# A change to a kernel

A Trainium2 kernel in raw Bass. Each change is traced through the code before it is run; then its result is given, and at the end why.

## The inputs

From the reference program:

~~~python
D_MODEL = 1024
BATCH = 1
SEQ = 1024
DEPTH = 1
HEAD_DIM = 64
N_Q_HEADS = 8
N_KV_HEADS = 2
GROUP = N_Q_HEADS // N_KV_HEADS
ATTN_WIDTH = N_Q_HEADS * HEAD_DIM
KV_WIDTH = N_KV_HEADS * HEAD_DIM
WINDOW = 128
BLOCK = 128
ROPE_THETA = 10000.0
LRU_WIDTH = D_MODEL // 2
LRU_HEADS = 8
LRU_BLOCK = LRU_WIDTH // LRU_HEADS
LRU_C = 8.0
CONV_WIDTH = 4
N_EXPERTS = 32
TOP_K = 4
D_EXPERT = D_MODEL
SWIGLU_LIMIT = 7.0
SWIGLU_ALPHA = 1.702
MOE_CHUNK = 128
NORM_EPS = 1e-6
NEG_INF = -1e30
IN_SPLITS = (ATTN_WIDTH, KV_WIDTH, KV_WIDTH, LRU_WIDTH, LRU_WIDTH, D_MODEL, D_MODEL)
IN_WIDTH = sum(IN_SPLITS)
kernel_name = "hybrid_swa_sink_rglru_moe_block"
_drawn_inputs = setup_inputs
def setup_inputs(seed: int = 0) -> dict:
    key = jax.random.key(seed)
    ks = jax.random.split(key, 24)
    f32 = jnp.float32
    nrm = lambda k, shape, scale: jax.random.normal(k, shape, f32) * scale
    a0 = jax.random.uniform(ks[9], (DEPTH, LRU_WIDTH), f32, 0.9, 0.999)
    s0 = a0 ** (1.0 / LRU_C)
    lru_lambda = jnp.log(s0) - jnp.log1p(-s0)
    return {
        "x": nrm(ks[0], (BATCH, SEQ, D_MODEL), 1.0),
        "positions": jnp.broadcast_to(jnp.arange(SEQ, dtype=jnp.int32), (BATCH, SEQ)),
        "norm_mix_g": 1.0 + nrm(ks[1], (DEPTH, D_MODEL), 0.02),
        "w_in": nrm(ks[2], (DEPTH, D_MODEL, IN_WIDTH), D_MODEL ** -0.5),
        "conv_w": nrm(ks[3], (DEPTH, CONV_WIDTH, LRU_WIDTH), CONV_WIDTH ** -0.5),
        "conv_b": nrm(ks[4], (DEPTH, LRU_WIDTH), 0.01),
        "w_rg": nrm(ks[5], (DEPTH, LRU_HEADS, LRU_BLOCK, LRU_BLOCK), LRU_BLOCK ** -0.5),
        "b_rg": nrm(ks[6], (DEPTH, LRU_WIDTH), 0.01),
        "w_ig": nrm(ks[7], (DEPTH, LRU_HEADS, LRU_BLOCK, LRU_BLOCK), LRU_BLOCK ** -0.5),
        "b_ig": nrm(ks[8], (DEPTH, LRU_WIDTH), 0.01),
        "lru_lambda": lru_lambda,
        "attn_sinks": nrm(ks[10], (DEPTH, N_Q_HEADS), 0.5),
        "w_attn_o": nrm(ks[11], (DEPTH, ATTN_WIDTH, D_MODEL), ATTN_WIDTH ** -0.5),
        "w_lru_o": nrm(ks[12], (DEPTH, LRU_WIDTH, D_MODEL), LRU_WIDTH ** -0.5),
        "w_out": nrm(ks[13], (DEPTH, D_MODEL, D_MODEL), D_MODEL ** -0.5),
        "norm_ffn_g": 1.0 + nrm(ks[14], (DEPTH, D_MODEL), 0.02),
        "w_router": nrm(ks[15], (DEPTH, D_MODEL, N_EXPERTS), D_MODEL ** -0.5),
        "b_router": nrm(ks[16], (DEPTH, N_EXPERTS), 0.01),
        "w_gate_up": nrm(ks[17], (DEPTH, N_EXPERTS, D_MODEL, 2 * D_EXPERT), D_MODEL ** -0.5),
        "b_gate_up": nrm(ks[18], (DEPTH, N_EXPERTS, 2 * D_EXPERT), 0.01),
        "w_down": nrm(ks[19], (DEPTH, N_EXPERTS, D_EXPERT, D_MODEL), D_EXPERT ** -0.5),
        "b_down": nrm(ks[20], (DEPTH, N_EXPERTS, D_MODEL), 0.01),
        "norm_final_g": 1.0 + nrm(ks[21], (D_MODEL,), 0.02),
    }
def setup_inputs(seed=0):
    import zlib
    import numpy as np
    out = dict(_drawn_inputs(seed))
    spreads = {}
    factors = {'b_rg': 22.093,
     'b_ig': 7.015,
     'attn_sinks': 8.0,
     'b_gate_up': 8.0,
     'b_down': 8.0,
     'norm_final_g': 7.556}
    for name, (base, spread) in spreads.items():
        noise = np.random.default_rng([zlib.crc32(name.encode()), seed]).standard_normal(out[name].shape)
        drawn = base * np.exp(spread * noise) if base else spread * noise
        out[name] = __import__('jax').numpy.asarray(drawn.astype(out[name].dtype))
    for name, factor in factors.items():
        out[name] = (out[name] * factor).astype(out[name].dtype)
    return out
~~~

## The kernel

This version passes the check below. Parts that the changes do not touch are left out, as marked.

~~~python
import concourse.bass as bass
from concourse import mybir
from contextlib import ExitStack
import math
SEQ, D = 1024, 1024
P = 128
NT = SEQ // P
KD = D // P
HALF = 512
N_Q, N_KV, HD = 8, 2, 64
GROUP = N_Q // N_KV
QW, KVW, LW = N_Q * HD, N_KV * HD, D // 2
LM = LW // P
CONV = 4
NE, TOPK = 32, 4
MAXS = 2 * NE
NJ = MAXS + 2
NU = 6
SLOTS = 8
TAIL = 32
QUART = P // TAIL
QC = D // QUART
UNIT = KD * HALF
SHIFT = 4
SUBS = 24
NBUF = 4
# ... lines 27 to 38 left out
NEG_INF = -1e30
# ... lines 40 to 46 left out
def hybrid_decoder_block(nc, x, positions, norm_mix_g, w_in, conv_w, conv_b, w_rg, b_rg, w_ig, b_ig,
# ... lines 48 to 52 left out
    ds = bass.ds
# ... lines 54 to 68 left out
    with ctx:
        def sb(name, shape, dt=f32):
            return ctx.enter_context(nc.sbuf_tensor(name, shape, dt))
        def sem(name):
            return ctx.enter_context(nc.semaphore(name))
        f32r = mybir.dt.float32r
        def sub_unit(n):
# ... lines 76 to 81 stand in the diff
        ring = sb("ring", [P, SLOTS * UNIT])
        at_s = next_base()
        region_s = sb("region_s", [P, LM * SEQ])
        at_a = next_base()
        region_a = sb("region_a", [P, A_COLS])
        at_m = next_base()
        region_m = sb("region_m", [P, LM * (SEQ + 3) + LM * SEQ])
        def over(name, shape, base, col):
            return nc.alloc_sbuf_tensor_at(name, shape, f32r, offset=base + 4 * col)
# ... lines 91 to 94 left out
        def half_slot(n, count=1):
            return ring[:, n * UNIT // 2:(n + count) * UNIT // 2]
# ... lines 97 to 113 left out
        wo_sb = [unit_view(half_slot(8, 2), KD), unit_view(half_slot(10, 2), KD)]
        mask_first = sb("mask_first", [P, 2 * P])[:]
        xin = unit_view(region_m[:, 0:NT * D], NT)
        xr = unit_view(region_m[:, 0:LM * (SEQ + 3)], LM)
        xc = unit_view(region_m[:, LM * (SEQ + 3):LM * (SEQ + 3) + LM * SEQ], LM)
        merged = unit_view(region_m[:, 0:KD * SEQ], KD)
        rows_g = region_m[:, 0:D]
        yrow = [region_m[:, D:2 * D], region_m[:, 3 * D:4 * D]]
# ... lines 122 to 131 stand in the diff
        at = [0]
        def take(n):
            at[0] += n
# ... lines 135 to 147 left out
        squares, ang, turn = region_a[:, 0:D], unit_view(region_a[:, D:D + NT * 32], NT), unit_view(region_a[:, D + NT * 32:D + 2 * NT * 32], NT)
        a2 = prob[0].rearrange("p h k -> p (h k)")
        at[0] = 0
        sgate = [[take(HALF) for _ in range(2)] for _ in range(2)]
        def pieces(name, count, width):
            col = at[0]
            take(count * width)
            return [over(f"{name}{n}", [P, width], at_a, col + n * width)[:] for n in range(count)]
# ... lines 156 to 162 stand in the diff
        m_lo = over("m_lo", [P, KD, SEQ], at_m, 0)
        at[0] = 0
        xb = [take(D), take(D)]
        h2 = [take(D), take(D)]
        h2T, gffn = take(D), take(D)
        logit = take(NT * NE).rearrange("p (t e) -> p t e", t=NT)
# ... lines 169 to 210 left out
        freq = sb("freq", [P, HD // 2])
        convw, convb = sb("convw", [P, CONV, LM]), sb("convb", [P, LM])
        brg, big, lam = sb("brg", [P, LM]), sb("big", [P, LM]), sb("lam", [P, LM])
        clam = sb("clam", [P, 6, LM])
        sink = sb("sink", [P, N_Q])
        ssq, rms, rinv = sb("ssq", [P, 3, NT]), sb("rms", [P, 3, NT]), sb("rinv", [P, 3, NT])
        mx, negm, sume, esink, rden = (sb(n, [P, N_Q]) for n in ("mx", "negm", "sume", "esink", "rden"))
        step_table = sb("step_table", [P, NJ], i32)
        ends = sb("ends", [P, 1], i32)
# ... lines 220 to 226 stand in the diff
            return psum[:, n * HALF:(n + count) * HALF]
        rows_tile_in = [sem(f"rows_tile_in{t}") for t in range(NT)]
        gmix_in, consts_in, small_built = sem("gmix_in"), sem("consts_in"), sem("small_built")
        ident_built, eps_built = sem("ident_built"), sem("eps_built")
        ssq_done, rms_done, rinv_done, xn_done, xT_done, hT_hi_done, hT_lo_done = (
            sem(n) for n in ("ssq_done", "rms_done", "rinv_done", "xn_done", "xT_done", "hT_hi_done", "hT_lo_done"))
        in_hi_done, in_lo_done = sem("in_hi_done"), sem("in_lo_done")
        wxr_in, wyr_in, wq_in, wkv_in, wao_in, wlo_in = (
            sem(n) for n in ("wxr_in", "wyr_in", "wq_in", "wkv_in", "wao_in", "wlo_in"))
        gates_in = [sem(f"gates_in{j}") for j in range(2)]
        wo_in = [sem(f"wo_in{j}") for j in range(2)]
        bd_in, sin_in, sin_done, clam_exp, clam_done = (sem(n) for n in ("bd_in", "sin_in", "sin_done", "clam_exp", "clam_done"))
        branch_mm, branch_out = sem("branch_mm"), sem("branch_out")
        conv_done, ix_done, expa_done, om_done, sqrt_done, scan_done, gelu_done, lru_done = (
            sem(n) for n in ("conv_done", "ix_done", "expa_done", "om_done", "sqrt_done", "scan_done", "gelu_done", "lru_done"))
        q_mm, kv_mm, rope_q_done, rope_k_done, v_done, qkT_mm, qkT_done = (
            sem(n) for n in ("q_mm", "kv_mm", "rope_q_done", "rope_k_done", "v_done", "qkT_mm", "qkT_done"))
        score_mm, score_read, negm_done, exp_done, prob_done = (
            sem(n) for n in ("score_mm", "score_read", "negm_done", "exp_done", "prob_done"))
        pT_mm, pT_done, pv_mm, oT_done = (sem(n) for n in ("pT_mm", "pT_done", "pv_mm", "oT_done"))
        gate_mm, sgate_done, merged_done = (sem(n) for n in ("gate_mm", "sgate_done", "merged_done"))
        gate_hi, gate_lo, o_hi_done, o_lo_done, ow_hi_done, o_mm = (
            sem(n) for n in ("gate_hi", "gate_lo", "o_hi_done", "o_lo_done", "ow_hi_done", "o_mm"))
        wo_hi_done, wo_lo_done, m_hi_done, m_lo_done = (sem(n) for n in ("wo_hi_done", "wo_lo_done", "m_hi_done", "m_lo_done"))
        columns_done, columns_mm = sem("columns_done"), sem("columns_mm")
        bias_in, bias_done, filled = sem("bias_in"), sem("bias_done"), sem("filled")
        wo_mm, x2_done, h2_done, h2T_mm, h2T_done, logit_mm, logit_done = (
            sem(n) for n in ("wo_mm", "x2_done", "h2_done", "h2T_mm", "h2T_done", "logit_mm", "logit_done"))
        xb_in, acc_out, h2_out = ([sem(f"{n}{q}") for q in range(2)] for n in ("xb_in", "acc_out", "h2_out"))
        gffn_in = sem("gffn_in")
        gexp_in, gexp_done, mask_done, rank_mm, slot_done, entry_built, scattered, count_mm, table_done = (
# ... lines 258 to 264 stand in the diff
        rows_in, trows_in = sem("rows_in"), sem("trows_in")
        hi_done, lo_done, sub_mm, rows_lo_done, act_lo_done = (
            sem(n) for n in ("hi_done", "lo_done", "sub_mm", "rows_lo_done", "act_lo_done"))
        sel_ready, gsig_done, glu_step, act_done, actT_mm, actT_done, y_done, added = (
            sem(n) for n in ("sel_ready", "gsig_done", "glu_step", "act_done", "actT_mm", "actT_done", "y_done", "added"))
        trowsT_mm, trowsT_done, tgate_mm, tup_mm, tgsig_done, tglu_step, tact_done, tactT_mm, tactT_done, tdown_mm, ty_done, tadded = (
            sem(n) for n in ("trowsT_mm", "trowsT_done", "tgate_mm", "tup_mm", "tgsig_done", "tglu_step", "tact_done",
                             "tactT_mm", "tactT_done", "tdown_mm", "ty_done", "tadded"))
        fin_done, stored = sem("fin_done"), sem("stored")
        dve_step, pool_step, reg_seen = sem("dve_step"), sem("pool_step"), sem("reg_seen")
# ... lines 275 to 281 left out
        def wait_reg(eng, signal, value):
            eng.wait_ge(signal, value)
            eng.sem_inc(reg_seen)
# ... lines 285 to 288 left out
        def _(sp):
# ... lines 290 to 308 left out
            with nc.allow_non_contiguous_dma("small vectors, one element per partition"):
                for dst, src in loads:
                    sp.dma_start(dst, src).then_inc(consts_in, 16)
# ... lines 312 to 331 left out
            sp.dma_start(wo_sb[0], w_out_v[:, :, 0:HALF]).then_inc(wo_in[0], 16)
            sp.wait_ge(gate_mm, KD * KD)
            sp.dma_start(wo_sb[1], w_out_v[:, :, HALF:D]).then_inc(wo_in[1], 16)
            sp.wait_ge(o_mm, 16 * KD)
            def unit(i, e):
# ... lines 337 to 340 left out
                sp.dma_start(wu[i], s_).then_inc(w_arrived[i], 16)
# ... lines 342 to 354 left out
                unit(i, 0)
            sp.wait_ge(table_done, 1)
            with sp.Fori(0, MAXS) as j:
# ... lines 358 to 364 stand in the diff
                            wait_reg(sp, tdown_mm, before + tail + 1)
                        unit(i, e_next)
                sp.nop()
            total = sp.value_load(ends[0:1, 0:1], min_val=1, max_val=MAXS)
# ... lines 369 to 375 stand in the diff
            for t in range(NT):
                sp.wait_ge(fin_done, t + 1)
                sp.dma_start(out_t[t], fin[t]).then_inc(stored, 16)
            sp.wait_ge(stored, 16 * NT)
        @block.tensor
        def _(pe):
            mm = nc.tensor.matmul
# ... lines 383 to 395 left out
            def branch(n):
# ... lines 397 to 400 left out
                if kind in ("r", "i"):
                    if kind == "r" and th == 0:
                        pe.wait_ge(conv_done, m + 1)
                    mm(bank(4 + n % 4), bd[:, "ri".index(kind), m, :], xc[:, m, toks], start=True, stop=True).then_inc(branch_mm, 1)
                    return
                hi, lo = {"x": (wxr_hi, wxr_lo), "y": (wyr_hi, wyr_lo)}[kind]
# ... lines 407 to 457 left out
            def scores(b):
# ... lines 459 to 464 left out
                for h in range(GROUP):
                    for at_, width, slot_ in keys:
                        for g in range(N_KV):
                            rows = slice(64 * g, 64 * g + 64)
# ... lines 469 to 500 left out
            def gate_piece(n):
                j, k = n // KD, n % KD
                first, final = k == 0, k == KD - 1
                hi, lo = g_hi[n % 2], g_lo[j % 2][:, k, :]
# ... lines 505 to 634 left out
            pe.sem_inc(sub_mm, NBUF)
            pe.sem_inc(tgate_mm)
            pe.sem_inc(tup_mm)
            pe.sem_inc(tdown_mm)
# ... lines 639 to 642 left out
            for q in range(4):
                last = tr(bank(0)[0:1, q * P:(q + 1) * P], tab_c[:, q:q + 1], ident[:])
            last.then_inc(columns_mm, 1)
# ... lines 646 to 658 stand in the diff
                        hi, lo = (rows_hi, rows_lo) if i < 4 else (act_hi, act_lo)
                        pe.wait_ge(hi_done, j * SUBS + n + 1)
# ... lines 661 to 685 stand in the diff
                            half = ACT_T.index(n)
                            pe.wait_ge(act_done, j * 2 + half + 1)
# ... lines 688 to 695 stand in the diff
                                for k in range(KD):
                                    last = tr(bank(7)[:, k * TAIL:(k + 1) * TAIL], rows_tg[0:TAIL, k * P:(k + 1) * P], ident[0:TAIL, 0:TAIL])
# ... lines 698 to 708 stand in the diff
                        if n == NEXT_ROWS_AT:
                            with pe.If(more > 0):
                                wait_reg(pe, rows_in, j * 16 + 32)
                                rows_turn()
                        if n == TAIL_ACT_AT:
                            with pe.If(tail > 0):
                                wait_reg(pe, tact_done, before + 1)
# ... lines 716 to 721 stand in the diff
                        acts_of = lambda k: actT_tail[:, (k % 2) * P + TAIL * (k // 2):(k % 2) * P + TAIL * (k // 2 + 1)]
                        tail_product(bank(3)[:, QC:2 * QC], (4, 5), acts_of).then_inc(tdown_mm, 1)
                    pe.nop()
        @block.scalar
        def _(act):
# ... lines 727 to 729 left out
            def square(t):
# ... lines 731 to 733 left out
                act.activation(rms[:, 0, t:t + 1], ssq[:, 0, t:t + 1], ACT.Sqrt, bias=eps[:], scale=1.0 / D).then_inc(rms_done, 1)
# ... lines 735 to 738 left out
            def in_high(dst, src, arrived):
                act.wait_ge(arrived, 16)
                for k in range(KD):
                    act.activation(dst[:, k, :], src[:, k, :], ACT.Copy, scale=gmix[:, k:k + 1]).then_inc(in_hi_done, 1)
            def branch_copy(n):
                kind, m, th = BRANCH[n]
                act.wait_ge(branch_mm, n + 1)
                if kind in ("r", "i"):
                    dst = xr[:, m, 3 + th * HALF:3 + (th + 1) * HALF] if kind == "r" else igate[:, m, th * HALF:(th + 1) * HALF]
                    act.activation(dst, bank(4 + n % 4), ACT.Sigmoid, bias=(brg if kind == "r" else big)[:, m:m + 1]).then_inc(branch_out, 1)
                else:
                    dst = xr[:, m, 3 + th * HALF:3 + (th + 1) * HALF] if kind == "x" else lruT[:, m, th * HALF:(th + 1) * HALF]
                    act.activation(dst, bank(4 + n % 4), ACT.Copy).then_inc(branch_out, 1)
# ... lines 752 to 931 left out
            for t in range(NT):
# ... lines 933 to 938 left out
                act.activation(rms[:, 1, t:t + 1], ssq[:, 1, t:t + 1], ACT.Sqrt, bias=eps[:], scale=1.0 / D).then_inc(rms_done, 1)
# ... lines 940 to 950 left out
            def high(n, j):
                i, k0 = sub_unit(n)
                if k0 == 0:
                    wait_reg(act, w_arrived[i], j * 16 + 16)
                act.wait_ge(sub_mm, j * SUBS + n + 1)
                act.activation(w_hi[:, n % NBUF, :], place[i][:, k0 * HALF:(k0 + 2) * HALF], ACT.Copy).then_inc(hi_done, 1)
# ... lines 957 to 959 left out
            for n in range(NBUF):
# ... lines 961 to 964 left out
            total = act.value_load(ends[0:1, 0:1], min_val=1, max_val=MAXS)
            with act.Fori(0, MAXS // 2) as pair:
                for u in range(2):
                    j = pair * 2 + u
# ... lines 969 to 981 stand in the diff
                            high(n, j)
                            if n == 8:
                                sigmoid(0)
# ... lines 985 to 988 left out
                            if n == 17:
                                with act.If(tail > 0):
                                    wait_reg(act, trowsT_mm, before + 1)
                                    act.activation(rowsT_tail, bank(7)[:, 0:KD * TAIL], ACT.Copy).then_inc(trowsT_done, 1)
                            if n == 19:
                                with act.If(tail > 0):
                                    wait_reg(act, tgate_mm, before + 2)
                                    act.activation(tail_sig, bank(1)[:, 0:QC], ACT.Sigmoid, scale=ALPHA).then_inc(tgsig_done, 1)
                            if n == 20:
                                actT_out(1)
                        with act.If(tail > 0):
                            wait_reg(act, tactT_mm, before + 1)
# ... lines 1001 to 1013 left out
                        with act.If(tail > 0):
                            wait_reg(act, tdown_mm, before + 2)
                            wait_reg(act, tadded, before * 16 + 16)
# ... lines 1017 to 1019 left out
            for t in range(NT):
# ... lines 1021 to 1023 left out
                act.activation(rms[:, 2, t:t + 1], ssq[:, 2, t:t + 1], ACT.Sqrt, bias=eps[:], scale=1.0 / D).then_inc(rms_done, 1)
        @block.gpsimd
        def _(pool):
            g = nc.gpsimd
            steps = [0]
            def then(ins):
                steps[0] += 1
                ins.then_inc(pool_step, 1)
                pool.wait_ge(pool_step, steps[0])
# ... lines 1033 to 1042 left out
            for m_ in (mask[:], mask_first):
# ... lines 1044 to 1046 left out
                ins = g.affine_select(out=m_, in_=m_, compare_op=ALU.is_ge, fill=NEG_INF, base=-1,
# ... lines 1048 to 1050 left out
                else:
                    ins.then_inc(small_built, 1)
# ... lines 1053 to 1057 left out
                            pattern=[[1, P]], channel_multiplier=-1).then_inc(small_built, 1)
            for dst, pattern, mult in ((iota_e, [[1, NE]], 0), (iota_p, [[0, 1]], 1),
                                       (iota_t, [[P, NT]], 0)):
                g.iota(dst[:], pattern=pattern, base=0, channel_multiplier=mult,
# ... lines 1062 to 1069 stand in the diff
            then(g.memset(fill[:, :, 0:1], FAR))
            then(g.memset(fill[:, :, 2:3], FAR * QUART))
            tab_rows = slot_tab[0:NE * SEQ].rearrange("(n p r) w -> n p r w", p=P, r=FILL)
            for n in range(NE * SEQ // (P * FILL)):
                g.dma_start(tab_rows[n], fill[:]).then_inc(filled, 16)
            for m in range(LM):
# ... lines 1076 to 1084 stand in the diff
                g.dma_start(xb[t], x_t[t]).then_inc(xb_in[t], 16)
            g.memset(entry, 0).then_inc(pool_step, 1)
            steps[0] += 1
            pool.wait_ge(pool_step, steps[0])
            g.iota(entry[:, :, :, 0], pattern=[[P, NT], [0, TOPK]], base=0, channel_multiplier=1).then_inc(entry_built, 1)
            g.iota(entry[:, :, :, 2], pattern=[[P * QUART, NT], [0, TOPK]], base=0, channel_multiplier=QUART).then_inc(entry_built, 1)
# ... lines 1091 to 1098 left out
            pool.wait_ge(filled, 16 * (NE * SEQ // (P * FILL)))
# ... lines 1100 to 1119 left out
            def tail_rows(u, e, c):
                for q in range(QUART):
                    g.dma_start(meta_t[TAIL * q:TAIL * (q + 1), u, :],
                                quarters[ds(e * (SEQ // TAIL) + c * QUART, 1)].rearrange("a s w -> (a s) w")).then_inc(tmeta_in, 16)
            def tail_gather(u, nth):
                wait_reg(pool, tmeta_in, nth * (16 * QUART) + 16 * QUART)
                g.tensor_tensor(out=add_at[:, u:u + 1], in0=meta_t[:, u, 2:3], in1=quart[:], op=ALU.add).then_inc(add_at_done, 1)
# ... lines 1127 to 1134 left out
            for half in (slice(0, HALF), slice(HALF, 3 * QC), slice(3 * QC, D)):
                signal = tadded if half.start == 3 * QC else added
                g.dma_start(gfin[:, half], norm_final_g[None, half].to_broadcast([P, half.stop - half.start])).then_inc(signal, 16)
            pool.wait_ge(table_done, 1)
            total = pool.value_load(ends[0:1, 0:1], min_val=1, max_val=MAXS)
            _, _, tail, _, _, _, _ = load_step(pool, 0)
# ... lines 1141 to 1144 left out
            with pool.Fori(0, MAXS // 2) as pair:
                for u in range(2):
                    j = pair * 2 + u
                    with pool.If(j < total):
                        _, _, tail, before, more, t_next, _ = load_step(pool, j)
                        e_next, c_next, _, _, _, _, _ = load_step(pool, j + 1)
                        wait_reg(pool, added, j * 16 + 32)
                        wait_reg(pool, tadded, before * 16 + 16)
                        with pool.If(more > 0):
                            g.dma_start(meta[:, 1 - u, :], chunks[ds(e_next * (SEQ // P) + c_next, 1)].rearrange("a s w -> (a s) w")).then_inc(meta_in, 16)
# ... lines 1155 to 1159 left out
                            with pool.If(t_next > 0):
                                with pool.If(tail > 0):
                                    wait_reg(pool, trowsT_mm, before + 1)
# ... lines 1163 to 1165 left out
                        g.indirect_dma_start(out=acc_rows, out_offset=bass.IndirectOffsetOnAxis(ap=meta[:, u, 0:1], axis=0),
                                             in_=yrow[u], in_offset=None, bounds_check=SEQ - 1, oob_is_err=False,
                                             compute_op=ALU.add).then_inc(added, 16)
                        with pool.If(tail > 0):
                            wait_reg(pool, add_at_done, before + 1)
                            wait_reg(pool, ty_done, before + 2)
                            g.indirect_dma_start(out=acc_rows.rearrange("t (q c) -> (t q) c", q=QUART),
                                                 out_offset=bass.IndirectOffsetOnAxis(ap=add_at[:, u:u + 1], axis=0),
                                                 in_=yrow_t, in_offset=None, bounds_check=SEQ * QUART - 1, oob_is_err=False,
                                                 compute_op=ALU.add).then_inc(tadded, 16)
                        pool.nop()
        @block.vector
        def _(dve):
            v = nc.vector
            steps = [0]
            def then(ins):
                steps[0] += 1
                ins.then_inc(dve_step, 1)
                dve.wait_ge(dve_step, steps[0])
# ... lines 1185 to 1217 left out
            def conv(m):
                dve.wait_ge(branch_out, 5 + m)
                then(v.tensor_scalar(xc[:, m, :], xr[:, m, 3:3 + SEQ], convw[:, 3, m:m + 1], convb[:, m:m + 1], ALU.mult, ALU.add))
                for c in (2, 1, 0):
                    ins = v.scalar_tensor_tensor(out=xc[:, m, :], in0=xr[:, m, c:c + SEQ], scalar=convw[:, c, m:m + 1],
# ... lines 1223 to 1240 left out
            v.scalar_tensor_tensor(out=clam[:, 5, :], in0=clam[:, 4, :], scalar=-2.0 * LRU_C, in1=clam[:, 2, :],
                                   op0=ALU.mult, op1=ALU.add).then_inc(clam_done, 1)
# ... lines 1243 to 1246 left out
            for dst, quarter in ((sin, 0.0), (cos, 0.25)):
# ... lines 1248 to 1256 left out
                ins = v.tensor_scalar(dst, dst, -pi, None, ALU.max)
                if quarter:
                    ins.then_inc(sin_in, 1)
# ... lines 1260 to 1263 left out
            for m in range(LM):
# ... lines 1265 to 1268 left out
                v.scalar_tensor_tensor(out=xr[:, m, 3:3 + SEQ], in0=a2, scalar=1.0, in1=xr[:, m, 3:3 + SEQ],
                                       op0=ALU.add, op1=ALU.mult).then_inc(om_done, 1)
            for m in range(LM):
                dve.wait_ge(sqrt_done, m + 1)
                then(v.tensor_tensor(out=xr[:, m, 3:3 + SEQ], in0=xr[:, m, 3:3 + SEQ], in1=igate[:, m, :], op=ALU.mult))
                v.tensor_tensor_scan(igate[:, m, :], xc[:, m, :], xr[:, m, 3:3 + SEQ], 0.0, ALU.mult, ALU.add).then_inc(scan_done, 1)
# ... lines 1275 to 1281 left out
            def rope(b, heads, mm_done, rope_done):
# ... lines 1283 to 1295 left out
                v.tensor_tensor(out=qk[:, heads, 32:64], in0=pa, in1=pb, op=ALU.add).then_inc(rope_done, 1)
# ... lines 1297 to 1301 left out
            def score_scale(b, g):
# ... lines 1303 to 1305 left out
                v.scalar_tensor_tensor(out=prob_of(b, g), in0=bank(2 + 2 * g, 2).rearrange("p (h k) -> p h k", h=GROUP),
                                       scalar=HD ** -0.5, in1=bc((mask[:] if b else mask_first)[:, None, :], [P, GROUP, 2 * P]),
                                       op0=ALU.mult, op1=ALU.add).then_inc(score_read, 1)
            def score_max(b, g):
# ... lines 1310 to 1314 left out
                v.tensor_tensor(out=esink[:, hs], in0=sink[:, hs], in1=negm[:, hs], op=ALU.add).then_inc(negm_done, 1)
# ... lines 1316 to 1322 left out
            def gate_low(n):
                j, k = n // KD, n % KD
                dve.wait_ge(gate_hi, n + 1)
                v.scalar_tensor_tensor(out=g_lo[j % 2][:, k, :], in0=g_sb[j % 2][:, k, :], scalar=gmix[:, k:k + 1],
                                       in1=g_hi[n % 2].bitcast(f32), op0=ALU.mult, op1=ALU.subtract).then_inc(gate_lo, 1)
            def wo_low(q):
                half, cols = q // 4, slice((q % 4) * D, (q % 4 + 1) * D)
                dve.wait_ge(wo_hi_done, q + 1)
                v.tensor_tensor(out=wo_lo[half][:, cols], in0=wo_sb[half].rearrange("p k n -> p (k n)")[:, cols],
                                in1=wo_hi[half][:, cols].bitcast(f32), op=ALU.subtract).then_inc(wo_lo_done, 1)
            def weight_low(r):
                j, k, q = r // 8, r // 2 % 4, r % 2
                cols = slice(j * P, (j + 1) * P)
                dve.wait_ge(ow_hi_done, r + 1)
                v.tensor_tensor(out=(wao_lo, wlo_lo)[q][:, k, cols], in0=(wao_sb, wlo_sb)[q][:, k, cols],
                                in1=ow_hi[r % 8].bitcast(f32), op=ALU.subtract)
            def out_low(p_):
                r, th = p_ // 2, p_ % 2
                k, q = r // 2 % 4, r % 2
                dve.wait_ge(o_hi_done, p_ + 1)
                v.tensor_tensor(out=o_lo[p_ % OBUF], in0=(oT, lruT)[q][:, k, th * HALF:(th + 1) * HALF],
# ... lines 1344 to 1361 stand in the diff
            lru_out(0)
            lru_out(1)
            for s in range(1, NT + 1):
# ... lines 1365 to 1385 left out
            def merge(j, th):
# ... lines 1387 to 1392 left out
                v.tensor_tensor(out=mg, in0=mg, in1=sgate[th][1], op=ALU.add).then_inc(merged_done, 1)
# ... lines 1394 to 1429 left out
            def top(t):
                dve.wait_ge(logit_mm, t + 1)
                v.tensor_tensor(out=logit[:, t, :], in0=bank(6)[:, 0:NE], in1=brt[:], op=ALU.add).then_inc(logit_done, 1)
                dve.wait_ge(logit_done, t + 1)
                then(v.max(top_v[:, t, :], logit[:, t, :]))
                v.tensor_tensor(out=gate4[:, t, :], in0=top_v[:, t, 0:TOPK], in1=bc(top_v[:, t, 0:1], [P, TOPK]),
                                op=ALU.subtract).then_inc(gexp_in, 1)
# ... lines 1437 to 1443 left out
            def place_rows(t):
# ... lines 1445 to 1450 left out
                v.scalar_tensor_tensor(out=at_slot[:, t, :], in0=iota_e[:], scalar=float(SEQ), in1=bank(7)[:, 0:NE],
                                       op0=ALU.mult, op1=ALU.add).then_inc(rank_read, 1)
# ... lines 1453 to 1465 left out
            def merged_low(t):
                dve.wait_ge(m_hi_done, t + 1)
                v.tensor_tensor(out=m_lo[:, :, t * P:(t + 1) * P], in0=merged[:, :, t * P:(t + 1) * P],
                                in1=m_hi[t % 2][:].bitcast(f32), op=ALU.subtract).then_inc(m_lo_done, 1)
# ... lines 1470 to 1474 left out
            for t in range(NT):
                dve.wait_ge(wo_mm, t + 1)
                dve.wait_ge(xb_in[t % 2], 16 * (t // 2 + 1))
                v.tensor_tensor(out=xb[t % 2], in0=bank(2 * (t % 2), 2), in1=xb[t % 2], op=ALU.add).then_inc(x2_done, 1)
                dve.wait_ge(rms_done, NT + t + 1)
                v.reciprocal(rinv[:, 1, t:t + 1], rms[:, 1, t:t + 1]).then_inc(rinv_done, 1)
                dve.wait_ge(rinv_done, NT + t + 1)
                v.scalar_tensor_tensor(out=h2[t % 2], in0=xb[t % 2], scalar=rinv[:, 1, t:t + 1], in1=gffn,
# ... lines 1483 to 1489 stand in the diff
                if t >= 3:
                    place_rows(t - 3)
            top(NT - 2)
            place_rows(NT - 3)
            v.tensor_scalar(first_row[:, :, 0], iota_t[:], iota_p, float(-FAR), ALU.add, ALU.add)
# ... lines 1495 to 1536 left out
            then(v.tensor_tensor(out=upto, in0=upto, in1=short, op=ALU.subtract))
            then(v.scalar_tensor_tensor(out=word, in0=chunk, scalar=32.0, in1=expert, op0=ALU.mult, op1=ALU.add))
            for part, unit_ in ((short, 256.0), (upto, 512.0), (again, 32768.0)):
                then(v.scalar_tensor_tensor(out=word, in0=part, scalar=unit_, in1=word, op0=ALU.mult, op1=ALU.add))
            for part, unit_ in ((short, 65536.0), (expert, 131072.0)):
                then(v.scalar_tensor_tensor(out=word[:, now], in0=part[:, later], scalar=unit_, in1=word[:, now],
                                            op0=ALU.mult, op1=ALU.add))
            then(v.tensor_copy(ends[:], cinc[:, NE - 1:NE]))
            v.tensor_copy(step_table[0:1], word).then_inc(table_done, 1)
# ... lines 1546 to 1552 stand in the diff
                v.tensor_tensor(out=w_lo[:, n % NBUF, :], in0=place[i][:, k0 * HALF:(k0 + 2) * HALF],
                                in1=w_hi[:, n % NBUF, :].bitcast(f32), op=ALU.subtract).then_inc(lo_done, 1)
# ... lines 1555 to 1560 stand in the diff
            for n in range(NBUF):
                low(n, 0)
            with dve.Fori(0, MAXS // 2) as pair:
                for u in range(2):
                    j = pair * 2 + u
                    with dve.If(j < total):
                        _, _, tail, before, more, _, e_next = load_step(dve, j)
                        def gate_part(half):
# ... lines 1569 to 1575 stand in the diff
                                                   op0=ALU.min, op1=ALU.mult).then_inc(act_done, 1)
                        def tail_glu_part():
                            wait_reg(dve, tgsig_done, before + 1)
                            v.tensor_tensor(out=tail_glu, in0=bank(1)[:, 0:QC], in1=tail_sig, op=ALU.mult).then_inc(tglu_step, 1)
                            wait_reg(dve, tup_mm, before + 2)
                            v.tensor_scalar(tail_act, bank(0)[:, 0:QC], LIMIT + 1.0, 1.0 - LIMIT, ALU.min, ALU.max).then_inc(tglu_step, 1)
                            wait_reg(dve, tglu_step, before * 2 + 2)
                            v.scalar_tensor_tensor(out=tail_act, in0=tail_glu, scalar=GLU_LIMIT, in1=tail_act,
                                                   op0=ALU.min, op1=ALU.mult).then_inc(tact_done, 1)
                        def actT_low(half):
                            dve.wait_ge(actT_done, j * 2 + half + 1)
                            v.tensor_tensor(out=act_lo[:, half * HALF:(half + 1) * HALF], in0=bank(2 * half),
                                            in1=act_hi[:, half * HALF:(half + 1) * HALF].bitcast(f32),
                                            op=ALU.subtract).then_inc(act_lo_done, 1)
                        for n in range(NBUF, SUBS):
# ... lines 1591 to 1601 left out
                            if n == 19:
                                with dve.If(tail > 0):
                                    tail_glu_part()
                            if n == 20:
                                actT_low(1)
# ... lines 1607 to 1617 stand in the diff
                v.reciprocal(rinv[:, 2, t:t + 1], rms[:, 2, t:t + 1]).then_inc(rinv_done, 1)
                dve.wait_ge(rinv_done, 2 * NT + t + 1)
                v.scalar_tensor_tensor(out=fin[t], in0=fin[t], scalar=rinv[:, 2, t:t + 1], in1=gfin,
                                       op0=ALU.mult, op1=ALU.mult).then_inc(fin_done, 1)
_INS = ["x", "positions", "norm_mix_g", "w_in", "conv_w", "conv_b", "w_rg", "b_rg", "w_ig", "b_ig", "lru_lambda",
        "attn_sinks", "w_attn_o", "w_lru_o", "w_out", "norm_ffn_g", "w_router", "b_router", "w_gate_up", "b_gate_up",
        "w_down", "b_down", "norm_final_g"]
# ... lines 1625 to 1635 left out
    half = HD // 2
# ... lines 1637 to 1644 left out
~~~

## The check

Each version is built for the chip and then run in the instruction-level simulator with its race detector on. The run must end, and the outputs must be finite and agree with the reference within bounds. A version can fail by a data race, a semaphore race, a deadlock, NaN or inf, wrong values, a read of memory that it has not written, or a refusal by the build. The simulator fills memory that was never written with NaN and refuses most reads of bytes that still belong to an earlier tile.

## Change 1, to the kernel above

~~~diff
--- before.py
+++ after.py
@@ -76,6 +76,9 @@
             if n < 16:
                 return n // 4, 2 * (n % 4)
             return 4 + (n - 16) // 2 % 2, 4 * ((n - 16) // 4) + 2 * (n % 2)
+        def unit_end(i, j):
+            n = (3, 7, 11, 15, 21, 23)[i]
+            return j * SUBS + NBUF + n + 1
         def next_base():
             return -(-nc.sbuf_base // 32) * 32
         at_ring = next_base()
@@ -122,10 +125,11 @@
         rows_tg = region_m[:, 4 * D:5 * D]
         rowsT_tail = region_m[:, 5120:5120 + KD * TAIL]
         actT_tail = region_m[:, 5376:5376 + 2 * P]
-        sel_cur = region_m[:, 7680:7680 + P // 2].bitcast(bf16)
+        sel_cur = over("sel_cur", [P, P], at_m, 7680)[:]
+        sel_tail = over("sel_tail", [P, 9 * TAIL], at_m, 7680 + P)[:]
         igate = unit_view(region_s[:, :], LM)
         oT = unit_view(region_s[:, :], GROUP)
-        bias3 = region_s[:, 0:1536].bitcast(bf16)
+        bias2 = over("bias2", [P, 3 * HALF], at_s, 0)[:]
         place = [ring[:, (i + SHIFT) % SLOTS * UNIT:((i + SHIFT) % SLOTS + 1) * UNIT] for i in range(NU)]
         wu = [unit_view(p_, KD) for p_ in place]
         gfin = region_s[:, 3 * SEQ:4 * SEQ]
@@ -156,7 +160,7 @@
         g_hi = [over(f"g_hi{n}", [P, 2 * P], at_m, 7 * SEQ + n * 2 * P)[:] for n in range(2)]
         o_hi, o_lo = pieces("o_hi", OBUF, HALF), pieces("o_lo", OBUF, HALF)
         ow_hi = pieces("ow_hi", 2 * GROUP, P)
-        bstage = half_slot(4, 2)[:, 0:3 * D]
+        bstage = half_slot(4, 2)[:, 0:3 * HALF]
         wo_lo = [over(f"wo_lo{q}", [P, UNIT], at_ring, (4 + q) * UNIT) for q in range(2)]
         wo_hi = [over(f"wo_hi{q}", [P, UNIT], at_ring, (6 + q) * UNIT) for q in range(2)]
         m_hi = [over(f"m_hi{q}", [P, KD, P], at_s, 1536 + q * D) for q in range(2)]
@@ -220,7 +224,7 @@
         meta, meta_t = (sb(n, [P, 2, 4], i32) for n in ("meta", "meta_t"))
         add_at = sb("add_at", [P, 2], i32)
         quart = sb("quart", [P, 1], i32)
-        eq = sb("eq", [P, NE], bf16)
+        eq = sb("eq", [P, NE])
         fill = sb("fill", [P, FILL, 4], i32)
         psum = ctx.enter_context(nc.psum_tensor("psum", [P, 8 * HALF], f32))
         def bank(n, count=1):
@@ -258,7 +262,6 @@
             sem(n) for n in ("gexp_in", "gexp_done", "mask_done", "rank_mm", "slot_done", "entry_built", "scattered",
                              "count_mm", "table_done"))
         w_arrived = [sem(f"w_arrived{i}") for i in range(NU)]
-        unit_mm = [sem(f"unit_mm{i}") for i in range(NU)]
         first_built, first_meta = sem("first_built"), sem("first_meta")
         rank_read, rowsT_mm, rowsT_done, meta_in, tmeta_in, add_at_done = (
             sem(n) for n in ("rank_read", "rowsT_mm", "rowsT_done", "meta_in", "tmeta_in", "add_at_done"))
@@ -358,7 +361,7 @@
                 _, _, tail, before, more, _, e_next = load_step(sp, j)
                 with sp.If(more > 0):
                     for i in range(NU):
-                        wait_reg(sp, unit_mm[i], j + 1)
+                        wait_reg(sp, sub_mm, unit_end(i, j))
                         if i in (0, 1):
                             wait_reg(sp, (tgate_mm, tup_mm)[i], before + tail + 1)
                         if i == 4:
@@ -369,7 +372,7 @@
             _, _, _, tails, _, _, _ = load_step(sp, total)
             wait_reg(sp, added, total * 16 + 32)
             wait_reg(sp, tadded, tails * 16 + 16)
-            wait_reg(sp, unit_mm[5], total)
+            wait_reg(sp, sub_mm, unit_end(5, total - 1))
             wait_reg(sp, tdown_mm, tails + 1)
             for t in range(NT):
                 sp.dma_start(fin[t], acc_t[t]).then_inc(rows_tile_in[t], 16)
@@ -646,13 +649,16 @@
             pe.wait_ge(table_done, 1)
             total = pe.value_load(ends[0:1, 0:1], min_val=1, max_val=MAXS)
             pe.wait_ge(bias_done, 1)
-            BIAS_COL = (0, D, HALF, D + HALF, 2 * D, 2 * D + HALF)
             with pe.Fori(0, MAXS) as j:
                 with pe.If(j < total):
                     _, _, tail, before, more, _, _ = load_step(pe, j)
-                    def bias(dst, i, c, width, rows):
-                        return mm(dst, sel_cur[0:96, 0:rows], bias3[0:96, BIAS_COL[i] + c:BIAS_COL[i] + c + width],
-                                  start=False, stop=True)
+                    def bias(dst, i, c, width, rows, first):
+                        half, at_ = ((0, 0), (1, 0), (0, HALF), (1, HALF), (0, D), (1, D))[i]
+                        part_ = slice(64 * half, 64 * half + 64)
+                        return mm(dst, sel_cur[part_, 0:rows], bias2[part_, at_ + c:at_ + c + width], start=first, stop=not first)
+                    def bias_pair(i):
+                        bias(bank(i), i, 0, HALF, P, True)
+                        bias(bank(i + 1), i + 1, 0, HALF, P, True)
                     def piece(n):
                         i, k0 = sub_unit(n)
                         buf = n % NBUF
@@ -661,25 +667,30 @@
                         for q in range(2):
                             ks = slice((k0 + q) * P, (k0 + q + 1) * P)
                             wh = w_hi[:, buf, q * HALF:(q + 1) * HALF]
-                            mm(bank(i), hi[:, ks], wh, start=(k0 + q == 0), stop=False)
+                            mm(bank(i), hi[:, ks], wh, start=False, stop=False)
                             mm(bank(i), lo[:, ks], wh, start=False, stop=False)
                         pe.wait_ge(lo_done, j * SUBS + n + 1)
                         for q in range(2):
                             last = mm(bank(i), hi[:, (k0 + q) * P:(k0 + q + 1) * P], w_lo[:, buf, q * HALF:(q + 1) * HALF],
-                                      start=False, stop=False)
+                                      start=False, stop=(k0 + q == KD - 1))
                         last.then_inc(sub_mm, 1)
-                        if k0 + 2 == KD:
-                            if i == 0:
-                                pe.wait_ge(sel_ready, j + 1)
-                            bias(bank(i), i, 0, HALF, P).then_inc(unit_mm[i], 1)
                     def tail_product(dst, units, stat_of):
                         for k in range(KD):
                             for q in range(QUART):
                                 i, c = units[q // 2], QC * (q % 2)
-                                mm(dst[TAIL * q:TAIL * (q + 1), :], stat_of(k), wu[i][:, k, c:c + QC], start=(k == 0), stop=False)
-                        for q in range(QUART):
-                            last = bias(dst[TAIL * q:TAIL * (q + 1), :], units[q // 2], QC * (q % 2), QC, TAIL)
+                                last = mm(dst[TAIL * q:TAIL * (q + 1), :], stat_of(k), wu[i][:, k, c:c + QC],
+                                          start=False, stop=(k == KD - 1))
                         return last
+                    def tail_bias_pair(q):
+                        for half in range(2):
+                            part_, c = slice(64 * half, 64 * half + 64), (3 + 2 * half - q) * TAIL
+                            mm(bank(1 - half)[:, 0:QC], sel_tail[part_, c:c + P], bias2[part_, QC * q:QC * (q + 1)],
+                               start=(q == 0), stop=False)
+                    def tail_bias_down(q):
+                        mm(bank(3)[:, QC:2 * QC], sel_tail[:, (3 - q) * TAIL:(3 - q) * TAIL + P],
+                           bias2[:, D + QC * q:D + QC * (q + 1)], start=(q == 0), stop=False)
+                    pe.wait_ge(sel_ready, j + 1)
+                    bias_pair(0)
                     pe.wait_ge(rows_lo_done, j + 1)
                     for n in range(SUBS):
                         if n in ACT_T:
@@ -688,8 +699,9 @@
                             for k in range(4):
                                 last = tr(bank(2 * half)[:, k * P:(k + 1) * P], act_rows[half][:, k * P:(k + 1) * P], ident[:])
                             last.then_inc(actT_mm, 1)
-                        if n == 12:
+                        if n == 8:
                             wait_reg(pe, ty_done, before + 1)
+                            bias_pair(2)
                         if n == TAIL_ROWS_AT:
                             with pe.If(tail > 0):
                                 wait_reg(pe, trows_in, before * 16 + 16)
@@ -698,11 +710,14 @@
                                 last.then_inc(trowsT_mm, 1)
                         if n == 16:
                             pe.wait_ge(y_done, j * 2 + 1)
+                            bias_pair(4)
                         if n in (16, 20):
                             pe.wait_ge(act_lo_done, j * 2 + (n - 16) // 4 + 1)
                         if n == TAIL_GU_AT:
                             with pe.If(tail > 0):
                                 wait_reg(pe, trowsT_done, before + 1)
+                                for q in range(QUART):
+                                    tail_bias_pair(q)
                                 rows_of = lambda k: rowsT_tail[:, k * TAIL:(k + 1) * TAIL]
                                 tail_product(bank(1)[:, 0:QC], (0, 2), rows_of).then_inc(tgate_mm, 1)
                                 tail_product(bank(0)[:, 0:QC], (1, 3), rows_of).then_inc(tup_mm, 1)
@@ -716,6 +731,8 @@
                                 for half in range(2):
                                     last = tr(bank(3)[:, half * P:(half + 1) * P], tail_act[:, half * P:(half + 1) * P], ident[:])
                                 last.then_inc(tactT_mm, 1)
+                                for q in range(2):
+                                    tail_bias_down(q)
                         piece(n)
                     with pe.If(tail > 0):
                         wait_reg(pe, tactT_done, before + 1)
@@ -969,13 +986,13 @@
                     with act.If(j < total):
                         _, _, tail, before, more, _, _ = load_step(act, j)
                         def sigmoid(half):
-                            act.wait_ge(unit_mm[2 * half], j + 1)
+                            act.wait_ge(sub_mm, unit_end(2 * half, j))
                             act.activation(gsig[half], bank(2 * half), ACT.Sigmoid, scale=ALPHA).then_inc(gsig_done, 1)
                         def actT_out(half):
                             act.wait_ge(actT_mm, j * 2 + half + 1)
                             act.activation(act_hi[:, half * HALF:(half + 1) * HALF], bank(2 * half), ACT.Copy).then_inc(actT_done, 1)
                         def output(half):
-                            act.wait_ge(unit_mm[4 + half], j + 1)
+                            act.wait_ge(sub_mm, unit_end(4 + half, j))
                             act.activation(yrow[u][:, half * HALF:(half + 1) * HALF], bank(4 + half), ACT.Copy,
                                            scale=meta[:, u, 1:2].bitcast(f32)).then_inc(y_done, 1)
                         for n in range(NBUF, SUBS):
@@ -1062,8 +1079,8 @@
                        allow_small_or_imprecise_dtypes=True).then_inc(small_built, 1)
             for q in range(QUART):
                 then(g.memset(quart[TAIL * q:TAIL * (q + 1), :], q))
-            then(g.memset(eq[0:96, :], 0.0))
-            for q in range(3):
+            then(g.memset(eq[:], 0.0))
+            for q in range(QUART):
                 then(g.affine_select(out=eq[32 * q:32 * q + 32, :], in_=eq[32 * q:32 * q + 32, :], compare_op=ALU.not_equal,
                                      fill=1.0, base=0, pattern=[[-1, NE]], channel_multiplier=1))
             then(g.memset(fill[:], 0))
@@ -1076,9 +1093,10 @@
                 pool.wait_ge(branch_out, BRANCH.index(("i", m, 1)) + 1)
                 g.tensor_tensor(out=igate[:, m, :], in0=igate[:, m, :], in1=xc[:, m, :], op=ALU.mult).then_inc(ix_done, 1)
             pool.wait_ge(o_mm, 16 * KD)
-            for q in range(3):
-                g.dma_start(bstage[32 * q:32 * q + 32, 0:2 * D], b_gate_up[0]).then_inc(bias_in, 16)
-                g.dma_start(bstage[32 * q:32 * q + 32, 2 * D:3 * D], b_down[0]).then_inc(bias_in, 16)
+            for q in range(QUART):
+                c = q // 2
+                g.dma_start(bstage[32 * q:32 * q + 32, 0:D], b_gate_up[0][:, c * D:(c + 1) * D]).then_inc(bias_in, 16)
+                g.dma_start(bstage[32 * q:32 * q + 32, D:D + HALF], b_down[0][:, c * HALF:(c + 1) * HALF]).then_inc(bias_in, 16)
             pool.wait_ge(merged_done, 2 * KD)
             g.dma_start(gffn, norm_ffn_g[0][None, :].to_broadcast([P, D])).then_inc(gffn_in, 16)
             for t in range(2):
@@ -1344,18 +1362,17 @@
                                 in1=o_hi[p_ % OBUF].bitcast(f32), op=ALU.subtract).then_inc(o_lo_done, 1)
             def bias_part(j):
                 if j == 0:
-                    dve.wait_ge(bias_in, 96)
-                    then(v.tensor_scalar(bstage[0:96, D:2 * D], bstage[0:96, D:2 * D], 1.0, None, ALU.add))
-                    then(v.tensor_copy(bias3[0:96, :], bstage[0:96, :]))
+                    dve.wait_ge(bias_in, 128)
+                    then(v.tensor_scalar(bstage[64:P, 0:D], bstage[64:P, 0:D], 1.0, None, ALU.add))
                 if j == 1:
-                    then(v.tensor_tensor(out=bstage[0:96, :], in0=bstage[0:96, :], in1=bias3[0:96, :], op=ALU.subtract))
+                    then(v.tensor_copy(bias2, bstage))
                 if j == 2:
-                    v.tensor_copy(bias3[32:64, :], bstage[32:64, :])
-                    then(v.tensor_copy(bias3[64:96, :], bstage[64:96, :]))
-                if j == 3:
-                    then(v.tensor_tensor(out=bstage[64:96, :], in0=bstage[64:96, :], in1=bias3[64:96, :], op=ALU.subtract))
-                if j == 4:
-                    v.tensor_copy(bias3[64:96, :], bstage[64:96, :]).then_inc(bias_done, 1)
+                    for q in (1, 3):
+                        rows = slice(32 * q, 32 * q + 32)
+                        ins = v.tensor_tensor(out=bias2[rows], in0=bstage[rows], in1=bias2[rows].bitcast(f32), op=ALU.subtract)
+                        if q == 1:
+                            then(ins)
+                    ins.then_inc(bias_done, 1)
                     dve.wait_ge(bias_done, 1)
             rope_kv(0)
             rope_q(0)
@@ -1483,7 +1500,7 @@
                                        op0=ALU.mult, op1=ALU.mult).then_inc(h2_done, 1)
                 if t + 2 < NT:
                     merged_low(t + 2)
-                if 1 <= t <= 5:
+                if 1 <= t <= 3:
                     bias_part(t - 1)
                 if t >= 2:
                     top(t - 2)
@@ -1546,7 +1563,10 @@
             dve.wait_ge(table_done, 1)
             total = dve.value_load(ends[0:1, 0:1], min_val=1, max_val=MAXS)
             def selector(e):
-                v.tensor_copy(sel_cur[0:96, :], eq[0:96, ds(e, 1)].to_broadcast([96, P])).then_inc(sel_ready, 1)
+                v.tensor_copy(sel_cur, eq[:, ds(e, 1)].to_broadcast([P, P]))
+                for rows, c in ((slice(0, 64), 3 * TAIL), (slice(64, P), 5 * TAIL)):
+                    ins = v.tensor_copy(sel_tail[rows, c:c + TAIL], eq[rows, ds(e, 1)].to_broadcast([64, TAIL]))
+                ins.then_inc(sel_ready, 1)
             def low(n, j):
                 i, k0 = sub_unit(n)
                 dve.wait_ge(hi_done, j * SUBS + n + 1)
@@ -1555,6 +1575,7 @@
             def rows_low():
                 v.tensor_tensor(out=rows_lo[:], in0=bank(6, 2), in1=rows_hi[:].bitcast(f32),
                                 op=ALU.subtract).then_inc(rows_lo_done, 1)
+            then(v.memset(sel_tail.bitcast(f32), 0.0))
             selector(0)
             dve.wait_ge(rowsT_done, 1)
             rows_low()
@@ -1569,7 +1590,7 @@
                             dve.wait_ge(gsig_done, j * 2 + half + 1)
                             v.tensor_tensor(out=glu[half], in0=bank(2 * half), in1=gsig[half], op=ALU.mult).then_inc(glu_step, 1)
                         def up_part(half):
-                            dve.wait_ge(unit_mm[2 * half + 1], j + 1)
+                            dve.wait_ge(sub_mm, unit_end(2 * half + 1, j))
                             v.tensor_scalar(act_rows[half], bank(2 * half + 1), LIMIT + 1.0, 1.0 - LIMIT, ALU.min, ALU.max).then_inc(glu_step, 1)
                             dve.wait_ge(glu_step, j * 4 + 2 * half + 2)
                             v.scalar_tensor_tensor(out=act_rows[half], in0=glu[half], scalar=GLU_LIMIT, in1=act_rows[half],
@@ -1607,11 +1628,10 @@
                         with dve.If(more > 0):
                             dve.wait_ge(rowsT_done, j + 2)
                             rows_low()
+                            wait_reg(dve, sub_mm, unit_end(4, j))
+                            selector(e_next)
                             for n in range(NBUF):
                                 low(n, j + 1)
-                            wait_reg(dve, unit_mm[5], j + 1)
-                            wait_reg(dve, tdown_mm, before + tail + 1)
-                            selector(e_next)
                         dve.nop()
             for t in range(NT):
                 dve.wait_ge(rms_done, 2 * NT + t + 1)
~~~

### Trace

1. The diff in order.
- `unit_end(i, j)` turns a unit into a `sub_mm` count.
- `sel_cur` becomes f32r, 128 columns at region_m 7680. `sel_tail` is new, 288 columns at 7808. `bias2` is f32r, 1536 columns at region_s 0.
- `bstage` shrinks to 1536 columns. `eq` becomes fp32 and fills 128 partitions. The `unit_mm` semaphores go.
- SP waits on `sub_mm`.
- PE: bias matmuls now open banks 0-5, and products use `start=False`. `tail_bias_pair` opens banks 1 and 0, and `tail_bias_down` opens bank 3 columns 256-511.
- ACT waits on `sub_mm`.
- Pool builds `eq` in four blocks and issues eight bias DMAs.
- DVE: `bias_part` has three stages, `selector` does three copies and moves ahead of the `low` prefetch, and `sel_tail` gets a memset.

2. `unit_end`. `sub_unit` gives unit 0 n=0..3, unit 1 n=4..7, unit 2 n=8..11, unit 3 n=12..15. For n=16,17 it is unit 4 (k0 0,2); 18,19 unit 5; 20,21 unit 4 (k0 4,6); 22,23 unit 5. The last pieces are 3, 7, 11, 15, 21, 23, matching the tuple. `pe.sem_inc(sub_mm, NBUF)` adds 4 first, so piece n of step j leaves 24j+4+n+1, as coded. For j=0, unit 0 that is 8; for `total-1` with total=40, unit 5 gives 936+28=964=40*24+4, the final count. It closes.

3. What did `unit_mm` also carry? Its increment sat on the closing bias matmul. The bias is now first, and matmuls complete in program order (the Trainium skill, TensorE page). Piece 3's increment therefore implies the bias in bank 0. SP's reload of unit i also needs the ACT and DVE reads finished; `pe.wait_ge(lo_done, ...)` precedes the last matmuls of each piece. Closed.

4. Bias contents. Partitions 0-31 and 32-63 hold gate and the first half of down; 64-95 and 96-127 hold up and the second half. The DMAs add 8*16=128, equal to `wait_ge(bias_in, 128)`. The +1.0 covers partitions 64-127, columns 0-1023, which is up only. Stage 1 copies to rounded `bias2`. Stage 2 subtracts on q=1 and q=3, leaving the remainder there. `eq` has a one at e in all four blocks, so K=64 sums high and low. The table gives units 0,2,4 half 0 and 1,3,5 half 1 at columns 0, 512, 1024: correct. `bias_done` rises on the q=3 subtraction, behind q=1's `then`.

5. Is `bias2` inside old territory? 3072 bf16 columns were 1536 words; `m_hi` begins at 1536. No overlap. `bstage` needs 1536 of 4096 columns.

6. Selector space. 7680+128=7808, +288=8096, below 4108+4096=8204. `m_lo` and `merged` reach 8192, but DVE has passed `wo_mm` for all tiles before the table and the memset. Whether an omitted view sits at 7744-8096 during the expert phase is not printed. The memset covers all of `sel_tail` and is waited by `then`, so no unwritten column is read.

7. Tail selector geometry. Rows 0-63 have ones at columns 96-127, rows 64-127 at 160-191. Gate, q=0: window 96-223, ones in output rows 0-31. q=3: window 0-127, rows 96-127. Up, q=0: window 160-287 (end 288 fits), rows 0-31. q=3: window 64-191, rows 96-127. Down, q=0: window 96, lower ones in rows 0-31, upper in rows 64-95, that is quarters 0 and 2 from columns 1024-1279. q=1 serves quarters 1 and 3. Correct.

8. Accumulation. The `start=True` matmul has M=128, so all quadrants of the bank clear and its own columns are set. The following `start=False` matmuls add. Bank 3's clear drops the bits of the tail transposes in columns 0-255, but clearing leaves data (the Trainium skill, PSUM page). K=64 tiles at row 0 and row 64 go to different banks in every pair. No row-tile collision within a pair.

9. Do the earlier bank openings meet old readers? Banks 0 and 1 at the top of j+1: bank 0 was read for `act_hi`/`act_lo`, and PE waited `act_lo_done` 2j+1 at n=16; bank 1 was read before `act_done`. With a tail, `tact_done` covers both tail reads. Banks 2 and 3 at n=8: bank 2 is covered by `act_lo_done` 2j+2 at n=20, and bank 3's tail result by `ty_done >= before+1`, moved from 12 to 8. ACT's tail copy belongs to step j-1 and needs only `tdown_mm` and an earlier `tadded`, so no cycle. Banks 4 and 5 at n=16 rest on `y_done` 2j+1; the wait must pass at j=0 before any output, so there is an initial increment, its line omitted. With one, all 2j outputs are complete.

10. Selector rewrite. DVE waits `unit_end(4, j)`, piece 21. `sel_cur` was last read at n=16. `sel_tail` was last read at `TAIL_ACT_AT`, safe if that is at most 21. Its value is left out. PE waits `sel_ready` j+1 before reading the new one. The three copies run on DVE's FIFO queue with the increment on the last. Of DVE's own work, its wait for piece 21 needs only lows 0-21 and parts issued before it, such as the one behind `act_lo_done`, so no deadlock.

11. Does `tail_bias_down` meet ACT in bank 3? The transposes signal `tactT_mm`, then PE writes bank 3 columns 256-511 without waiting `tactT_done`. ACT proceeds after `wait_reg(act, tactT_mm, before + 1)`, presumably reading bank 3 columns 0-255. Bytes are disjoint, the bank is not. ACT's `high(23, j)` orders it after piece 19, which closes the pair if `TAIL_ACT_AT` is at most 19. At 20 or 21 it stays formally open, though ACT may still be in `high(23)` while two 256-column matmuls pass. Constant and ACT read are both omitted, so the hazard is possible, not shown.

12. Startup and operands. `bank(0)` column transposes are read before `table_done`, which PE awaits. `eq` grows 64 bytes. The memset uses an fp32 view; the broadcast copies write f32r. The bias matmuls have both operands f32r at the same start partition.

13. Weighing. Arithmetic, counts, contents and windows close. The riskiest new access is bank 3 under `tail_bias_down`; its line of closure is `act.wait_ge(sub_mm, j * SUBS + n + 1)` at n=23, if the omitted position allows. Next is `sel_tail` against `unit_end(4, j)`. Neither is proven a fault, so a pass is forecast, with a data race as the main alternative.

Verdict before the run: it passes the check (chance of passing: 62 in 100).

### Result

The version failed with a data race.

~~~text
PsumBankConflict: PSUM bank conflict (core 0): Activation READ(psum) and the earlier PE WRITE(psum) both use PSUM bank 3, partitions 0-31, and nothing orders them: the earlier instruction is PE instruction #3254 and engine Activation is only synchronized with PE instructions through #3252.
Prior Instruction I-4120 :  PE Matmult out=[dt.float32@psum_set+1792:[[4096, 128], [1, 256]]] in=[dt.float32r@bias2_71_set+1280:[[1536, 128], [1, 256]], dt.float32r@sel_tail_70_set+64:[[288, 128], [1, 128]]] start_tensor_calc=False stop_tensor_calc=False tile_size=(128, 128) tile_position=(0, 0) 
Current Instruction I-5697 : ACT Activation out=[dt.float32@region_m_set+5376:[[8204, 128], [1, 256]]] in=[dt.float32@psum_set+1536:[[4096, 128], [1, 256]], 0, 1, 0] func=ActivationFunctionType.Copy  update:S[tactT_done]++1
~~~

## Trying a fix

Step 11 found it: `psum`+1792 is bank 3 column 256, `bias2`+1280 and `sel_tail`+64 give `tail_bias_down(1)`. ACT's synchronization stops at #3252, likely the `tactT_mm` transpose, before PE #3254. `tactT_mm` must cover both biases; `high(23, j)` not closing it puts them after piece 19, so `selector` should wait too.

~~~diff
--- before.py
+++ after.py
@@ -688,5 +688,5 @@
                                start=(q == 0), stop=False)
                     def tail_bias_down(q):
-                        mm(bank(3)[:, QC:2 * QC], sel_tail[:, (3 - q) * TAIL:(3 - q) * TAIL + P],
+                        return mm(bank(3)[:, QC:2 * QC], sel_tail[:, (3 - q) * TAIL:(3 - q) * TAIL + P],
                            bias2[:, D + QC * q:D + QC * (q + 1)], start=(q == 0), stop=False)
                     pe.wait_ge(sel_ready, j + 1)
@@ -731,7 +731,7 @@
                                 for half in range(2):
                                     last = tr(bank(3)[:, half * P:(half + 1) * P], tail_act[:, half * P:(half + 1) * P], ident[:])
+                                for q in range(2):
+                                    last = tail_bias_down(q)
                                 last.then_inc(tactT_mm, 1)
-                                for q in range(2):
-                                    tail_bias_down(q)
                         piece(n)
                     with pe.If(tail > 0):
@@ -1630,4 +1630,5 @@
                             rows_low()
                             wait_reg(dve, sub_mm, unit_end(4, j))
+                            wait_reg(dve, tactT_mm, before + tail)
                             selector(e_next)
                             for n in range(NBUF):
~~~

Matmuls complete in order, so `tactT_mm` on the second bias orders both bank 3 writes before ACT's read, and the transposed data survives the cleared bits. The count stays one per tail, so `before + tail` is reached without needing the new selector, and it covers every `sel_tail` read. Omitted views over `sel_tail` and any fault hidden by the first stop remain the risk; a pass is likelier than not. Chance of passing: 75 in 100.

The patched version passed the check.

The run confirms that `tactT_mm` on the second `tail_bias_down` removes the reported race; it was not made on a chip. The change's aim stays; ACT's copy now waits for two more matmuls. "so `selector` should wait too" is a guess at the left-out `TAIL_ACT_AT`: at 20 or 21 `unit_end(4, j)` already covers these reads. The need for that line is unproven.

## Why change 1 failed

The deciding rule is in the Trainium skill's PSUM page: guard by bank × quadrant, not by address. Before the change, PE's next bank 3 write waited for `tactT_done`. A chip is exposed too: the same page gives `PSUM_COLLISION` and mostly wrong data for the reader when the two overlap in time. Whether they would overlap here is not run.

The trace in hindsight. Step 11 reached the exact place but left it open. It leaned on `high(23, j)`, which by `act.wait_ge(sub_mm, j * SUBS + n + 1)` reaches 24j+24, the increment of piece 19 and no later. That orders the pair only if the tail block comes before piece 19's end, and the message's "only synchronized with PE instructions through #3252" excludes this.

Its other comfort, that ACT "may still be in `high(23)`" while the matmuls pass, is timing. A race detector needs an ordering, and an increment placed before two writes to the bank gives none.

Step 13 then named that `sub_mm` wait as the line of closure, although it held only on an unchecked condition. The semaphore written for this handoff, `tactT_mm`, visibly left out the two writes, which should have put a data race ahead of a pass.

Step 10's doubt about `selector` is not settled by the run: the patched version adds a wait there, and no message shows a race on `sel_tail`.

To carry over. When a change adds matmuls to a PSUM bank and quadrant after the increment that releases another engine to read there, check that something orders the pair, even when the columns are disjoint: for example, that the increment the reader waits for sits on the last of these writes or on a later matmul, or that these writes wait for the reader's own increment, directly or through another engine. Do not accept an incidental earlier semaphore or likely timing in its place.
